# Streaming phase: block-0 attention values loaded up front into separate slots, and the first weight, mix and row loads moved later

A Trainium2 kernel in raw Bass, reviewed for correctness before it was run.

## The reference

~~~python
import jax, jax.numpy as jnp
from jax import lax
import numpy as np
D_MODEL = 1024
BATCH = 1
SEQ = 2048
DEPTH = 1
DEC_BATCH = 1
DEC_SEQ = 64
PAST_LEN = 512
CHUNK = 64
Q_BLOCK = 128
MIX_WIDTH = D_MODEL
GLA_WIDTH = MIX_WIDTH // 2
GLA_HEADS = 4
GLA_DV = GLA_WIDTH // GLA_HEADS
GLA_DK = GLA_DV // 2
GLA_KEY = GLA_HEADS * GLA_DK
GATE_RANK = 16
GATE_NORM = 16.0
SB_WIDTH = MIX_WIDTH - GLA_WIDTH
SB_HEADS = 8
SB_HD = SB_WIDTH // SB_HEADS
D_FF = 4 * D_MODEL
EPS = 1e-6
SPLITS = (GLA_KEY, GLA_KEY, GLA_WIDTH, GLA_WIDTH, GATE_RANK, SB_WIDTH, SB_WIDTH, SB_WIDTH)
IN_COLS = sum(SPLITS)
SPLIT_IDX = [int(i) for i in np.cumsum(SPLITS)[:-1]]
kernel_name = 'gla_stickbreaking_hybrid_stream_step'
def rmsnorm(x, g):
    xf = x.astype(jnp.float32)
    return xf * lax.rsqrt(jnp.mean(xf * xf, axis=-1, keepdims=True) + EPS) * g.astype(jnp.float32)
def project(x, norm_g, w_in, w_a2, b_a2, q_g, k_g):
    B, T = x.shape[0], x.shape[1]
    xn = rmsnorm(x, norm_g).astype(x.dtype)
    proj = (xn @ w_in).astype(jnp.float32)
    gq, gk, gv, gate, alr, sq, sk, sv = jnp.split(proj, SPLIT_IDX, axis=-1)
    log_a = jax.nn.log_sigmoid(alr @ w_a2.astype(jnp.float32) + b_a2.astype(jnp.float32)) / GATE_NORM
    def heads(t, h):
        return t.reshape(B, T, h, -1).transpose(0, 2, 1, 3)
    gla = (heads(gq, GLA_HEADS) * GLA_DK ** -0.5, heads(gk, GLA_HEADS), heads(gv, GLA_HEADS), heads(log_a, GLA_HEADS))
    sb = (rmsnorm(sq.reshape(B, T, SB_HEADS, SB_HD), q_g),
          rmsnorm(sk.reshape(B, T, SB_HEADS, SB_HD), k_g),
          sv.reshape(B, T, SB_HEADS, SB_HD))
    return gla, sb, gate
def gla_chunk(S, inp):
    q, k, v, la = inp
    L = q.shape[2]
    b = jnp.cumsum(la, axis=2)
    causal = jnp.tril(jnp.ones((L, L), dtype=bool))
    diff = b[:, :, :, None, :] - b[:, :, None, :, :]
    decay = jnp.exp(jnp.where(causal[None, None, :, :, None], diff, -jnp.inf))
    scores = jnp.einsum('bhtd,bhsd,bhtsd->bhts', q, k, decay)
    o = jnp.einsum('bhts,bhsv->bhtv', scores, v) + jnp.einsum('bhtd,bhdv->bhtv', q * jnp.exp(b), S)
    b_end = b[:, :, -1:, :]
    S_new = jnp.exp(b_end[:, :, 0, :])[..., None] * S + jnp.einsum('bhsd,bhsv->bhdv', k * jnp.exp(b_end - b), v)
    return S_new, o
def gla_prompt(q, k, v, la):
    B, H, T, _ = q.shape
    n = T // CHUNK
    def chunks(t):
        return jnp.moveaxis(t.reshape(B, H, n, CHUNK, t.shape[-1]), 2, 0)
    S0 = jnp.zeros((B, H, GLA_DK, GLA_DV), jnp.float32)
    S, o = lax.scan(gla_chunk, S0, (chunks(q), chunks(k), chunks(v), chunks(la)))
    o = jnp.moveaxis(o, 0, 2).reshape(B, H, T, GLA_DV)
    return S, o
def sb_block(q, q_pos, k, v, k_pos):
    z = jnp.einsum('bqhd,bkhd->bhqk', q, k) * SB_HD ** -0.5
    mask = (k_pos[None, :] < q_pos[:, None])[None, None]
    log_beta = jax.nn.log_sigmoid(z)
    l = jnp.where(mask, jax.nn.log_sigmoid(-z), 0.0)
    c = lax.cumsum(l, axis=3, reverse=True) - l
    w = jnp.where(mask, jnp.exp(log_beta + c), 0.0)
    return jnp.einsum('bhqk,bkhd->bqhd', w, v)
def sb_prompt(q, k, v):
    B, T, H, d = q.shape
    nb = T // Q_BLOCK
    pos = jnp.arange(T)
    qb = jnp.moveaxis(q.reshape(B, nb, Q_BLOCK, H, d), 1, 0)
    starts = jnp.arange(nb) * Q_BLOCK
    out = lax.map(lambda a: sb_block(a[0], a[1] + jnp.arange(Q_BLOCK), k, v, pos), (qb, starts))
    return jnp.moveaxis(out, 0, 1).reshape(B, T, H, d)
def finish(x, o_gla, gate, o_sb, gla_norm_g, w_out, norm2_g, w_up, w_down):
    B, T = x.shape[0], x.shape[1]
    og = rmsnorm(o_gla, gla_norm_g).transpose(0, 2, 1, 3).reshape(B, T, GLA_WIDTH) * jax.nn.silu(gate)
    mix = jnp.concatenate([og, o_sb.reshape(B, T, SB_WIDTH)], axis=-1).astype(x.dtype)
    h = x + mix @ w_out
    u = rmsnorm(h, norm2_g).astype(x.dtype) @ w_up
    return h + jnp.square(jax.nn.relu(u)) @ w_down
def setup_inputs(seed: int = 0) -> dict:
    key = jax.random.key(seed)
    ks = jax.random.split(key, 20)
    f32 = jnp.float32
    nrm = lambda k, s, sc: jax.random.normal(k, s, f32) * sc
    return {
        'x_prompt': nrm(ks[0], (BATCH, SEQ, D_MODEL), 1.0),
        'x_sample': nrm(ks[1], (DEC_BATCH, DEC_SEQ, D_MODEL), 1.0),
        'cache_sb_k': nrm(ks[2], (DEPTH, DEC_BATCH, PAST_LEN, SB_HEADS, SB_HD), 1.0),
        'cache_sb_v': nrm(ks[3], (DEPTH, DEC_BATCH, PAST_LEN, SB_HEADS, SB_HD), 1.0),
        'state_gla': nrm(ks[4], (DEPTH, DEC_BATCH, GLA_HEADS, GLA_DK, GLA_DV), 0.5),
        'norm1_g': 1.0 + nrm(ks[5], (DEPTH, D_MODEL), 0.02),
        'w_in': nrm(ks[6], (DEPTH, D_MODEL, IN_COLS), D_MODEL ** -0.5),
        'w_a2': nrm(ks[7], (DEPTH, GATE_RANK, GLA_KEY), GATE_RANK ** -0.5),
        'b_a2': nrm(ks[8], (DEPTH, GLA_KEY), 0.1),
        'q_norm_g': 1.0 + nrm(ks[9], (DEPTH, SB_HD), 0.02),
        'k_norm_g': 1.0 + nrm(ks[10], (DEPTH, SB_HD), 0.02),
        'gla_norm_g': 1.0 + nrm(ks[11], (DEPTH, GLA_DV), 0.02),
        'w_out': nrm(ks[12], (DEPTH, MIX_WIDTH, D_MODEL), MIX_WIDTH ** -0.5),
        'norm2_g': 1.0 + nrm(ks[13], (DEPTH, D_MODEL), 0.02),
        'w_up': nrm(ks[14], (DEPTH, D_MODEL, D_FF), D_MODEL ** -0.5),
        'w_down': nrm(ks[15], (DEPTH, D_FF, D_MODEL), D_FF ** -0.5),
    }
def reference(x_prompt, x_sample, cache_sb_k, cache_sb_v, state_gla, norm1_g, w_in, w_a2, b_a2,
              q_norm_g, k_norm_g, gla_norm_g, w_out, norm2_g, w_up, w_down):
    dt = x_prompt.dtype
    xp, xs = x_prompt, x_sample
    kp_l, vp_l, sp_l, ks_l, vs_l, ss_l = [], [], [], [], [], []
    P = cache_sb_k.shape[2]
    for l in range(DEPTH):
        lw = (norm1_g[l], w_in[l], w_a2[l], b_a2[l], q_norm_g[l], k_norm_g[l])
        tail = (gla_norm_g[l], w_out[l], norm2_g[l], w_up[l], w_down[l])
        gla_in, (sq, sk, sv), gate = project(xp, *lw)
        S_p, o_g = gla_prompt(*gla_in)
        o_s = sb_prompt(sq, sk, sv)
        xp = finish(xp, o_g, gate, o_s, *tail)
        kp_l.append(sk.astype(dt))
        vp_l.append(sv.astype(dt))
        sp_l.append(S_p.astype(dt))
        T = xs.shape[1]
        gla_in, (sq, sk, sv), gate = project(xs, *lw)
        S_s, o_g = gla_chunk(state_gla[l].astype(jnp.float32), gla_in)
        k_all = jnp.concatenate([cache_sb_k[l].astype(jnp.float32), sk], axis=1)
        v_all = jnp.concatenate([cache_sb_v[l].astype(jnp.float32), sv], axis=1)
        o_s = sb_block(sq, P + jnp.arange(T), k_all, v_all, jnp.arange(P + T))
        xs = finish(xs, o_g, gate, o_s, *tail)
        ks_l.append(sk.astype(dt))
        vs_l.append(sv.astype(dt))
        ss_l.append(S_s.astype(dt))
    return (xp, xs, jnp.stack(kp_l), jnp.stack(vp_l), jnp.stack(sp_l), jnp.stack(ks_l), jnp.stack(vs_l), jnp.stack(ss_l))
_drawn_inputs = setup_inputs
def setup_inputs(seed=0):
    import zlib
    import numpy as np
    out = dict(_drawn_inputs(seed))
    spreads = {}
    factors = {'q_norm_g': 52.858, 'gla_norm_g': 6.638, 'norm2_g': 3.265}
    for name, (base, spread) in spreads.items():
        noise = np.random.default_rng([zlib.crc32(name.encode()), seed]).standard_normal(out[name].shape)
        drawn = base * np.exp(spread * noise) if base else spread * noise
        out[name] = __import__('jax').numpy.asarray(drawn.astype(out[name].dtype))
    for name, factor in factors.items():
        out[name] = (out[name] * factor).astype(out[name].dtype)
    return out
~~~

## The kernel before

This version passed the check below.

Parts that the change does not touch are left out, as marked.

~~~python
from collections import namedtuple
from contextlib import ExitStack
import concourse.bass as bass
from concourse import mybir
F32 = mybir.dt.float32
F32R = mybir.dt.float32r
ALU = mybir.AluOpType
ACT = mybir.ActivationFunctionType
AX = mybir.AxisListType
P = 128
D = 1024
KC = D // P
SEQ, DEC, PAST = 2048, 64, 512
TILES = SEQ // P + 1
ROWS = TILES * P
KEYS = SEQ + PAST + P
NEW_KEY_COL = SEQ + PAST
GLA_HEADS, DK, DV = 4, 64, 128
SB_HEADS, HD = 8, 64
RANK = 16
GATE_NORM = 16.0
D_FF = 4 * D
EPS = 1e-6
NEG = -(2.0 ** 100)
CHUNK = 64
LEVELS = (32, 16, 8, 4, 2, 1)
C_GQK, C_GV, C_GATE, C_ALR, C_SQ, C_SK, C_SV = 0, 512, 1024, 1536, 1552, 2064, 2576
G_QK, G_V, G_GATE, SB_Q, SB_K, SB_V = range(6)
GROUP_COLS = (C_GQK, C_GV, C_GATE, C_SQ, C_SK, C_SV)
NG = len(GROUP_COLS)
FULL_BLOCKS = 3
BT = 4
LAST_BT = TILES - FULL_BLOCKS * BT
NB = FULL_BLOCKS + 1
NTS = [BT] * FULL_BLOCKS + [LAST_BT]
ROWS_BEFORE = [sum(NTS[:b]) for b in range(NB + 1)]
NC = PAST // P
PAIRS = KC // 2
W_RING = 5
WR = 4
SLOT = 3 * KC * 227.0
LAST = TILES - 1
NL = len(LEVELS)
DCOLS = (NL + 1) * P
SCOLS = NL * CHUNK + P
Use = namedtuple("Use", "at key by")
class Pool:
# ... lines 48 to 57 left out
    def sb(self, name, shape, dt=F32):
        return self.ctx.enter_context(self.nc.sbuf_tensor(f"{self.tag}_{name}", shape, dt))
    def ps(self, name, shape, dt=F32):
        return self.ctx.enter_context(self.nc.psum_tensor(f"{self.tag}_{name}", shape, dt))
    def sem(self, name):
        self.semaphores.append(self.nc.alloc_semaphore(f"{self.tag}_{name}"))
        return self.semaphores[-1]
    def sems(self, name, n):
        return [self.sem(f"{name}{i}") for i in range(n)]
    def block(self):
        return self.ctx.enter_context(self.nc.Block())
def raw(ap):
# ... lines 70 to 106 left out
class Front:
    def __init__(self):
# ... lines 109 to 135 left out
        for b in range(NB):
            for j in range(NTS[b]):
                T = (first[b + 1] - first[b]) / NTS[b]
# ... lines 139 to 158 left out
def phase_front(nc, x, cache_k, norm_g, w_in, w_a2, b_a2, qg, kg, ident, gla_g, state_in, sum_mats, end_mat, score_mask,
# ... lines 160 to 162 left out
    NW = NB * NG * PAIRS
    with Pool(nc, "fr") as m:
# ... lines 165 to 249 left out
        def _(sp):
# ... lines 251 to 279 left out
            def w_loads():
                for k in range(NW):
                    q, i = k // PAIRS, k % PAIRS
                    yield (-91e3, -90e3, -88e3, -87e3)[k] if k < WR else plan.split(k - WR) + 200
                    if k >= WR:
                        sp.wait_ge(s_wl, k - WR + 1)
# ... lines 286 to 374 left out
            Streams(gains(), x_loads(), constants(), w_loads(), cache_loads(), log_a_stores(), kept_stores(), key_stores(),
                    transposed_stores(), gla_loads(), gate_loads(), mix_stores(), states()).to(1e12)
            for s, n, per in ((s_la, TILES, 16), (s_sd, len(plan.items), 64), (s_ngd, len(plan.kept), 16)):
                for q in range(2):
                    sp.wait_ge(s[q], per * ((n + 1 - q) // 2))
# ... lines 380 to 382 left out
            sp.wait_ge(s_so, 32)
        @block.tensor
        def _(pe):
            pe.wait_ge(s_c, 32)
            pe.wait_ge(s_cs, 3)
            def dense():
                for n, s in enumerate(plan.slots):
# ... lines 390 to 397 left out
                    for k in range(KC):
                        pair = first + k // 2
                        if j == 0 and k % 2 == 0:
                            pe.wait_ge(s_wl, pair + 1)
                        hi, lo = wh[:, pair % W_RING, k % 2], wl[:, pair % W_RING, k % 2]
                        for i, (xx, ww) in enumerate(((xh, hi), (xh, lo), (xl, hi))):
                            if k or i:
                                yield at + (3 * k + i) * SLOT / (3 * KC)
# ... lines 406 to 445 left out
            def gla():
                for use in plan.gp.uses:
# ... lines 448 to 458 left out
                    elif name[:2] == "pd":
                        a, i = int(name[2]), int(name[3])
                        if a == 0 and i == 0:
                            pe.wait_ge(s_ll, t + 1)
                            if t == 0:
                                pe.wait_ge(s_am, 2)
                        lo, hi = ((0, 512), (512, DCOLS))[i]
                        pe.matmul(bank[:, 0:hi - lo], lah[:, a * P:(a + 1) * P], am[:, lo:hi], start=True, stop=False)
                        mm = pe.matmul(bank[:, 0:hi - lo], lal[:, a * P:(a + 1) * P], am[:, lo:hi], start=False, stop=True)
                        if i == 1:
                            pe.matmul(bank[:, hi - lo:512], ae[:], lah[:, a * P:(a + 1) * P], start=True, stop=False)
                            mm = pe.matmul(bank[:, hi - lo:512], ae[:], lal[:, a * P:(a + 1) * P], start=False, stop=True)
                    elif name in ("sc1", "sc3"):
                        a = int(name[2]) // 2
# ... lines 473 to 510 left out
            Streams(dense(), pieces(), gla()).to(1e12)
        @block.scalar
        def _(act):
            act.preload_act_table_set("natural_log_exp_and_others")
# ... lines 515 to 604 left out
            def item_columns():
                for c in range(len(plan.items)):
                    yield plan.tt.at("t", c, 0, 0) + 900
                    if c >= 2:
# ... lines 609 to 621 left out
            def decays():
                for t in range(TILES):
                    for a in range(2):
                        for i, (lo, hi) in enumerate(((0, 512), (512, DCOLS))):
                            key = f"pd{a}{i}", t
                            yield plan.gp.at(*key) + 0.01 * plan.T[t]
# ... lines 628 to 633 left out
                            if i == 1:
                                act.activation(ke[:, a * P:(a + 1) * P], bank[:, hi - lo:512], ACT.Exp, scale=1.0 / GATE_NORM)
                            act.activation(ex[:, a, lo:hi], bank[:, 0:hi - lo], ACT.Exp, scale=1.0 / GATE_NORM).then_inc(s_gpa, 1)
            def gla_rows():
                for t in range(TILES):
# ... lines 639 to 652 left out
            Streams(constants(), squares(), high_halves(), splits(), softplus(), evacuations(), item_columns(),
                    gla_columns(), decays(), gla_rows()).to(1e12)
        @block.vector
        def _(dve):
            dve.memset(st[:, 0, 0], 0.0).then_inc(s_sp, 1)
# ... lines 658 to 736 left out
            def item_rests():
                for c in range(len(plan.items)):
                    yield plan.tt.at("t", c, 0, 0) + 1700
                    dve.wait_ge(s_qh, c + 1)
# ... lines 741 to 816 left out
            Streams(alr_halves(), norms(), low_halves(), rests(), ranks(), log_a(), gates(), item_sums(), item_scales(), item_rests(),
                    products(0, 0.20), products(1, 0.55), end_keys(), masked(), new_states(), level_sums(0, 0.60), level_sums(1, 0.76),
                    normed()).to(1e12)
        @block.gpsimd
        def _(pool):
            pool.memset(half_pow[:], -0.5).then_inc(s_cs, 1)
# ... lines 823 to 891 left out
MTS = [2, 4, 4, 4, 3]
MB = len(MTS)
MT = max(MTS)
W = MT * P
FIRST = [sum(MTS[:b]) for b in range(MB + 1)]
PROMPT = MTS[:-1] + [MTS[-1] - 1]
TOKENS = [n * P for n in MTS[:-1]] + [PROMPT[-1] * P + DEC]
FG = 256
FC = FG // P
NFG = D_FF // FG
OG = D // FG
UGENS, DGENS = OG // 2 + NFG, OG // 2 + NFG
BANKS = 4
MG = 4
UT = 4
NK = SEQ // P
Job = namedtuple("Job", "block heads keys sample")
Unit = namedtuple("Unit", "job e h tile n lo first last")
def attention_jobs():
    jobs = []
    for b in range(MB):
        heads = UT // PROMPT[b] if b == 0 else 1
        jobs += [Job(b, tuple(range(h, h + heads)), FIRST[b] + PROMPT[b], False) for h in range(0, SB_HEADS, heads)]
    jobs += [Job(MB - 1, (h, h + 1), PAST // P + 1, True) for h in range(0, SB_HEADS, 2)]
    return jobs
def attention_units(jobs):
    units = []
    for k, job in enumerate(jobs):
        for e, h in enumerate(job.heads):
            for i in range(1 if job.sample else PROMPT[job.block]):
                n = job.keys if job.sample else FIRST[job.block] + i + 1
                hi = n
                while hi > 0:
                    lo = (hi - 1) // UT * UT
                    units.append(Unit(k, e, h, MTS[-1] - 1 if job.sample else i, hi - lo, lo, hi == n, lo == 0))
                    hi = lo
    return units
def dense_order():
    for j in range(MTS[0]):
        yield "mix", 0, 0, j
    for b in range(MB):
# ... lines 933 to 947 left out
        for j in rest:
            yield "hid", b, 0, j
        for part in range(1, len(up_banks(b, 0))):
            yield "up", b, 0, part
        for g in range(NFG if b == MB - 1 else NFG - 1):
# ... lines 953 to 976 left out
def up_banks(b, g):
    cuts = range(len(up_cuts(b, g)))
    return [(f, i) for i in cuts for f in range(FC)] if g == 0 else [(f, i) for f in range(FC) for i in cuts]
CHAIN = 3000.0
T_MM, T_256, T_512, T_TR = 13.0, 120.0, 227.0, 110.0
class Plan:
    def __init__(self):
        self.use, self.start, self.end = {}, [], []
        self.u_end, self.d_end = [], []
        at = 0.0
        def bank(key, cost):
            self.use[key] = len(self.end)
            self.start.append(at)
            self.end.append(at + cost)
            return at + cost
        for kind, b, g, j in dense_order():
# ... lines 993 to 995 left out
            elif kind == "out":
                at = bank((kind, b, g, j), 3 * KC * T_256)
                if j == MTS[b] - 1:
                    (self.u_end if on_u(kind, g, b) else self.d_end).append(len(self.end))
            elif kind == "up" and g == 0:
                if j == 0 and b == 0:
                    at += CHAIN
                f, i = up_banks(b, g)[j]
                at = bank((kind, b, g, f, i), 3 * KC * (up_cuts(b, g)[i][1] / 2.4 + T_MM))
                if j == len(up_banks(b, g)) - 1:
                    self.d_end.append(len(self.end))
            elif kind == "up":
                for f in range(FC):
# ... lines 1009 to 1011 left out
                    at = end
                self.u_end.append(len(self.end))
            else:
                for n in range(2):
                    at = bank((kind, b, g, j, n), 3 * FC * T_512)
                if j == MTS[b] - 1:
                    (self.u_end if on_u(kind, g, b) else self.d_end).append(len(self.end))
        self.total = at
        first = [self.start[self.use["mix", b, 0, 0]] for b in range(MB)]
        last = [self.end[self.use["mix", b, 1 if b else MTS[0] - 1, 1]] for b in range(MB)]
        self.region = [(-100e3, 0.0)] + [(last[b], first[b + 1]) for b in range(MB - 1)]
    def full(self, *key):
        return self.use[key] + 1
# ... lines 1025 to 1028 left out
def weave(plan, ranges, streams, parts):
    for b in range(MB):
        lo, hi = plan.region[b]
        first, n = ranges[b]
        slots = n + 5
        for i in range(slots):
# ... lines 1035 to 1037 left out
            for k, part in enumerate(parts):
                part(unit)
                streams.to(lo + (hi - lo) * (i + (k + 1) / len(parts)) / slots - 1.0)
    streams.to(plan.total + 1e9)
def phase_stream(nc, qT, kT, new_v, cache_v, ident, diag_mask, mix, x, w_out, norm_g, w_up, w_down, y):
    plan = Plan()
    jobs = attention_jobs()
    units = attention_units(jobs)
    NU = len(units)
    ranges = []
    for b in range(MB):
        mine = [k for k, un in enumerate(units) if jobs[un.job].block == b]
        ranges.append((mine[0], len(mine)))
    tiles_done = [sum(un.last for un in units[:k]) for k in range(NU + 1)]
    followed = [sum(not un.last for un in units[:k]) for k in range(NU + 1)]
    job_first = [min(k for k, un in enumerate(units) if un.job == q) for q in range(len(jobs))]
    job_last = [max(k for k, un in enumerate(units) if un.job == q) for q in range(len(jobs))]
    kq_need, v_need = [], []
    for k, job in enumerate(jobs):
        kq_need.append((kq_need[k - 2] if k >= 2 else 0) + 80)
        v_need.append((v_need[k - 2] if k >= 2 else 0) + (32 if job.sample else 16) * len(job.heads))
    with Pool(nc, "st") as m:
        idt = m.sb("idt", [P, P])
        idr = m.sb("idr", [P, P], F32R)
        dmr = m.sb("dmr", [P, P], F32R)
        gb = m.sb("gb", [P, D])
        half_pow = m.sb("half_pow", [P, 1])
        kt = m.sb("kt", [P, 2, NK * P], F32R)
        qh = m.sb("qh", [P, 2, max(PROMPT) * P], F32R)
        ql = m.sb("ql", [P, 2, max(PROMPT) * P], F32R)
        v = m.sb("v", [P, 2, NK, HD])
        a = m.sb("a", [P, 2, 512])
        dm = a[:, 0, 0:P]
        g = m.sb("g", [P, 2, 512])
        ssum = m.sb("ssum", [P, 1])
        wt = m.sb("wt", [P, 3, 512])
        ms = m.sb("ms", [P, MT, 512])
        mg = m.sb("mg", [P, MG, 512])
        xh = m.sb("xh", [P, KC, W], F32R)
        xl = m.sb("xl", [P, KC, W], F32R)
        ya = m.sb("ya", [P, 2, MT, D])
        hn = m.sb("hn", [P, 3, D])
        ss = m.sb("ss", [P, 3, 3])
        ur = m.sb("ur", [P, KC, FG])
        uh = m.sb("uh", [P, KC, FG], F32R)
        ul = m.sb("ul", [P, KC, FG], F32R)
        dr = m.sb("dr", [P, FC, D])
        dh = m.sb("dh", [P, FC, D], F32R)
        dl = m.sb("dl", [P, FC, D], F32R)
        th = m.sb("th", [P, 2, FC, W], F32R)
        tl = m.sb("tl", [P, 2, FC, W], F32R)
        z = m.ps("z", [P, 2, 512])
        tp = m.ps("tp", [P, 512])
        po = m.ps("po", [P, 512])
        dp = m.ps("dp", [P, BANKS, 512])
        names = ("c", "cr", "cs", "z", "ab", "ex", "ln", "sp", "ss", "gt", "sc", "w", "tr", "wt", "pv", "of")
        s_c, s_cr, s_cs, s_z, s_ab, s_ex, s_ln, s_sp, s_ss, s_gt, s_sc, s_w, s_tr, s_wt, s_pv, s_of = [m.sem(n) for n in names]
        s_gb = m.sem("gb")
        s_kq, s_v = m.sems("kq", 2), m.sems("v", 2)
        names = ("full", "fd", "hi", "ur", "uh", "ul", "dr", "dh", "dl", "rl", "th", "sr", "sq", "msq", "rs", "hn")
        (s_full, s_fd, s_hi, s_ur, s_uh, s_ul, s_dr, s_dh, s_dl, s_rl, s_th, s_sr, s_sq, s_msq, s_rs, s_hn) = [m.sem(n) for n in names]
        s_mg, s_x, s_yo = m.sems("mg", MG), m.sems("x", MT), m.sems("yo", MT)
        block = m.block()
        rows_before = [sum(MTS[:b]) for b in range(MB + 1)]
        cuts_before = [[sum(FC * len(up_cuts(i, q)) for i in range(b) for q in range(NFG)) +
                        sum(FC * len(up_cuts(b, q)) for q in range(g)) for g in range(NFG)] for b in range(MB)]
        uh2, ul2, ur2 = [t[:].rearrange("p c n -> p (c n)").rearrange("p (f n) -> p f n", n=D) for t in (uh, ul, ur)]
        dr8, dh8, dl8 = [t[:].rearrange("p f n -> p (f n)").rearrange("p (c n) -> p c n", n=FG) for t in (dr, dh, dl)]
        def outs_done(b):
            return tiles_done[ranges[b][0] + ranges[b][1]]
        def chain_start(b, j, after):
            at = plan.done("out", b, OG - 1, j)
            if j >= 3:
                at = max(at, plan.done("hid", b, j - 3, 1))
            return min(at + after, plan.begun("hid", b, j, 0))
        def gen_start(end, i):
            return -60e3 if i == 0 else plan.end[end[i - 1] - 1]
        @block.sync
        def _(sp):
            sp.dma_start(idt[:], ident).then_inc(s_c, 16)
            sp.dma_start(dm, diag_mask).then_inc(s_c, 16)
            def load_kq(k):
                job, p = jobs[k], k % 2
                if k >= 2:
                    sp.wait_ge(s_z, job_last[k - 2] + 1)
                nq = P if job.sample else PROMPT[job.block] * P
                ne, h0 = len(job.heads), job.heads[0]
                key0, q0 = (SEQ, SEQ) if job.sample else (0, FIRST[job.block] * P)
                def load(dst, src):
                    sp.dma_start(raw(dst).rearrange("p (e n) -> p e n", e=ne), src.rearrange("e p n -> p e n")).then_inc(s_kq[p], 16)
                load(kt[:, p, 0:ne * job.keys * P], kT[h0:h0 + ne, :, key0:key0 + job.keys * P])
                for half in range(2):
                    ps = slice(64 * half, 64 * half + 64)
                    load(qh[ps, p, 0:ne * nq], qT[h0:h0 + ne, 0:64, q0:q0 + nq])
                    load(ql[ps, p, 0:ne * nq], qT[h0:h0 + ne, 64:128, q0:q0 + nq])
            def load_v(k):
                job, p = jobs[k], k % 2
                if k >= 2:
                    sp.wait_ge(s_pv, job_last[k - 2] + 1)
                for e, h in enumerate(job.heads):
                    cols = slice(h * HD, (h + 1) * HD)
                    at = e * job.keys
                    if job.sample:
                        sp.dma_start(v[:, p, at:at + PAST // P], cache_v[:, cols].rearrange("(t p) c -> p t c", p=P)).then_inc(s_v[p], 16)
                        sp.dma_start(v[0:DEC, p, at + PAST // P], new_v[SEQ:SEQ + DEC, cols]).then_inc(s_v[p], 16)
                    else:
                        sp.dma_start(v[:, p, at:at + job.keys], new_v[0:job.keys * P, cols].rearrange("(t p) c -> p t c", p=P)).then_inc(s_v[p], 16)
            def up_loads():
                i = 0
                for b in range(MB + 1):
                    groups = [] if b == MB else [("out", g) for g in range(OG) if on_u("out", g, b)]
                    groups += [("down", NFG - 1)] if b else []
                    groups += [] if b == MB else [("up", g) for g in range(1, NFG)]
                    for kind, g in groups:
                        yield -80e3 if i == 0 else gen_start(plan.u_end, i - 1)
                        if i:
                            sp.wait_ge(s_ul, 2 * i)
                        if kind == "down":
                            sp.dma_start(ur2, w_down[g * FG:, :].rearrange("(c p) n -> p c n", p=P)).then_inc(s_ur, 16)
                        else:
                            src = (w_out if kind == "out" else w_up)[:, g * FG:(g + 1) * FG]
                            sp.dma_start(ur[:], src.rearrange("(c p) n -> p c n", p=P)).then_inc(s_ur, 16)
                        i += 1
            def down_loads():
                for b in range(MB):
                    for k in range(DGENS):
                        i = b * DGENS + k
                        yield -80e3 if i == 0 else gen_start(plan.d_end, i - 1)
                        if i:
                            sp.wait_ge(s_dl, 2 * i)
                        if k <= OG // 2:
                            g = 2 * k + (b > 0)
                            src = w_out[:, g * FG:(g + 1) * FG] if k < OG // 2 else w_up[:, 0:FG]
                            sp.dma_start(dr8, src.rearrange("(c p) n -> p c n", p=P)).then_inc(s_dr, 16)
                        else:
                            f = k - OG // 2 - 1
                            sp.dma_start(dr[:], w_down[f * FG:(f + 1) * FG, :].rearrange("(c p) n -> p c n", p=P)).then_inc(s_dr, 16)
            def mix_loads():
                for b in range(MB):
                    for j in range(MTS[b]):
                        t = rows_before[b] + j
                        p = t % MG
                        if t < MG:
                            yield -70e3
                        else:
                            pb = max(i for i in range(MB) if rows_before[i] <= t - MG)
                            pj = t - MG - rows_before[pb]
                            yield plan.done("mix", pb, pj, 0)
                            sp.wait_ge(s_full, plan.full("mix", pb, pj, 0))
                        sp.dma_start(mg[:, p], rows(mix, t)).then_inc(s_mg[p], 16)
            def row_loads():
                for b in range(MB):
                    for j in range(MTS[b]):
                        if b == 0:
                            yield -70e3
                        else:
                            yield plan.begun("up", b - 1, 3, 0, 0)
                            if any(n > j for n in MTS[:b - 1]):
                                sp.wait_ge(s_yo[j], 16 * sum(n > j for n in MTS[:b - 1]))
                        sp.dma_start(ya[:, b % 2, j], rows(x, rows_before[b] + j)).then_inc(s_x[j], 16)
            def row_stores():
                for b in range(MB):
                    for j in range(MTS[b]):
                        yield plan.done("down", b, NFG - 1, j, 1)
                        sp.wait_ge(s_fd, plan.full("down", b, NFG - 1, j, 1))
                        t = rows_before[b] + j
                        n = DEC if t == TILES - 1 else P
                        sp.dma_start(y[t * P:t * P + n, :], ya[0:n, b % 2, j]).then_inc(s_yo[j], 16)
            def next_kq(u):
                if u(-1) is not None and u(-1) in job_first:
                    k = job_first.index(u(-1)) + 1
                    if 1 < k < len(jobs):
                        load_kq(k)
            def next_v(u):
                if u(3) is not None and u(3) in job_first:
                    k = job_first.index(u(3)) + 1
                    if 1 < k < len(jobs):
                        load_v(k)
            load_kq(0)
            load_v(0)
            load_kq(1)
            load_v(1)
            sp.dma_start(gb[:], bcast_rows(norm_g, D)).then_inc(s_gb, 16)
            weave(plan, ranges, Streams(up_loads(), down_loads(), mix_loads(), row_loads(), row_stores()), (next_kq, next_v))
            for j in range(MT):
                sp.wait_ge(s_yo[j], 16 * sum(n > j for n in MTS))
        @block.tensor
        def _(pe):
            pe.wait_ge(s_c, 32)
            pe.wait_ge(s_cr, 2)
            pe.wait_ge(s_cs, 3)
            def logits(u):
                un = units[u]
                p = un.job % 2
                job = jobs[un.job]
                if u == job_first[un.job]:
                    pe.wait_ge(s_kq[p], kq_need[un.job])
                if u >= 2:
                    pe.wait_ge(s_sc, u - 1)
                dst = z[:, u % 2, 0:un.n * P]
                key0 = (un.e * job.keys + un.lo) * P
                q0 = un.e * P if job.sample else (un.e * PROMPT[job.block] + un.tile) * P
                keys = kt[:, p, key0:key0 + un.n * P]
                pe.matmul(dst, qh[:, p, q0:q0 + P], keys, start=True, stop=False)
                mm = pe.matmul(dst, ql[:, p, q0:q0 + P], keys, start=False, stop=not un.first)
                if un.first:
                    mm = pe.matmul(z[:, u % 2, (un.n - 1) * P:un.n * P], idr[:], dmr[:], start=False, stop=True)
                mm.then_inc(s_z, 1)
            def transposes(u):
                pe.wait_ge(s_w, u + 1)
                if u >= 1:
                    pe.wait_ge(s_wt, u)
                for c in range(units[u].n):
                    mm = pe.transpose(tp[:, c * P:(c + 1) * P], g[:, u % 2, c * P:(c + 1) * P], idt[:])
                mm.then_inc(s_tr, 1)
            def values(u):
                un = units[u]
                p = un.job % 2
                tt = tiles_done[u]
                if u == job_first[un.job]:
                    pe.wait_ge(s_v[p], v_need[un.job])
                if un.first and tt >= 1:
                    pe.wait_ge(s_of, tt)
                pe.wait_ge(s_wt, u + 1)
                for c in range(un.n):
                    mm = pe.matmul(po[:, tt % 2 * HD:(tt % 2 + 1) * HD], wt[:, u % 3, c * P:(c + 1) * P],
                                   v[:, p, un.e * jobs[un.job].keys + un.lo + c],
                                   start=(un.first and c == 0), stop=(un.last and c == un.n - 1))
                mm.then_inc(s_pv, 1)
            def free(k):
                if k >= BANKS:
                    pe.wait_ge(s_fd, k - BANKS + 1)
            def mix_tile(b, j):
                t = rows_before[b] + j
                for a2 in range(2):
                    k = plan.use["mix", b, j, a2]
                    yield plan.start[k]
                    free(k)
                    if a2 == 0:
                        pe.wait_ge(s_mg[t % MG], 16 * (t // MG + 1))
                    elif j == 0:
                        pe.wait_ge(s_of, outs_done(b))
                    src = mg[:, t % MG] if a2 == 0 else ms[:, j]
                    for c in range(4):
                        mm = pe.transpose(dp[:, k % BANKS, c * P:(c + 1) * P], src[:, c * P:(c + 1) * P], idt[:])
                    mm.then_inc(s_full, 1)
            def out_tile(b, gg, j):
                k = plan.use["out", b, gg, j]
                yield plan.start[k]
                free(k)
                if gg == 0:
                    pe.wait_ge(s_fd, plan.full("mix", b, j, 1))
                if j == 0 and on_u("out", gg, b):
                    pe.wait_ge(s_ul, 2 * (up_gen("out", b, gg) + 1))
                elif j == 0:
                    pe.wait_ge(s_dl, 2 * (down_gen("out", b, gg) + 1))
                hi, lo = (uh, ul) if on_u("out", gg, b) else (dh8, dl8)
                n = 0
                for q, (xx, ww) in enumerate(((xh, hi), (xh, lo), (xl, hi))):
                    for c in range(KC):
                        if n:
                            yield plan.start[k] + n * T_256
                        mm = pe.matmul(dp[:, k % BANKS, 0:FG], xx[:, c, j * P:(j + 1) * P], ww[:, c, :],
                                       start=(q == 0 and c == 0), stop=(q == 2 and c == KC - 1))
                        n += 1
                mm.then_inc(s_full, 1)
            def hid_tile(b, j):
                for a2 in range(2):
                    k = plan.use["hid", b, j, a2]
                    yield plan.start[k]
                    free(k)
                    if a2 == 0:
# ... lines 1310 to 1334 left out
            def up_tile(b, gg):
                cuts = up_cuts(b, gg)
                yield plan.begun("up", b, gg, 0, 0)
                pe.wait_ge(s_ul, 2 * (up_gen("up", b, gg) + 1))
                hi, lo = uh, ul
                for f in range(FC):
                    ks = [plan.use["up", b, gg, f, i] for i in range(len(cuts))]
                    cost = (plan.end[ks[0]] - plan.start[ks[0]]) / (3 * KC)
                    n = 0
                    for q, (ww, xx) in enumerate(((hi, xh), (hi, xl), (lo, xh))):
                        for c in range(KC):
                            yield plan.start[ks[0]] + n * cost
# ... lines 1347 to 1354 left out
            def down_tile(b, gg, j):
                p = gg % 2
                for n in range(2):
# ... lines 1358 to 1360 left out
                    if j == 0 and n == 0:
                        if on_u("down", gg):
                            pe.wait_ge(s_ul, 2 * (up_gen("down", b, gg) + 1))
                        else:
                            pe.wait_ge(s_dl, 2 * (down_gen("down", b, gg) + 1))
                        pe.wait_ge(s_fd, plan.full("up", b, gg, FC - 1, len(up_cuts(b, gg)) - 1))
                    hi, lo = (uh2, ul2) if on_u("down", gg) else (dh, dl)
                    at = 0
                    for q, (tt, ww) in enumerate(((th, hi), (th, lo), (tl, hi))):
                        for f in range(FC):
                            if at:
# ... lines 1372 to 1390 left out
            def part0(u):
                if u(2) is not None:
                    transposes(u(2))
            def part1(u):
                if u(3) is not None:
                    values(u(3))
            def part2(u):
                if u(-1) is not None:
                    logits(u(-1))
            weave(plan, ranges, Streams(dense()), (part0, part1, part2))
        @block.scalar
        def _(act):
            act.preload_act_table_set("natural_log_exp_and_others")
# ... lines 1404 to 1424 left out
            def output(u):
                un = units[u]
                if un.last:
                    tt = tiles_done[u]
                    b = jobs[un.job].block
                    act.wait_ge(s_pv, u + 1)
                    if b and tt == outs_done(b - 1):
                        act.wait_ge(s_full, plan.full("mix", b - 1, MTS[b - 1] - 1, 1))
                    act.activation(ms[:, un.tile, un.h * HD:(un.h + 1) * HD], po[:, tt % 2 * HD:(tt % 2 + 1) * HD], ACT.Copy).then_inc(s_of, 1)
            def up_splits():
                for i in range(MB * UGENS):
                    yield gen_start(plan.u_end, i)
                    act.wait_ge(s_ur, 16 * (i + 1))
                    if i:
                        act.wait_ge(s_full, plan.u_end[i - 1])
                        act.wait_ge(s_ul, 2 * i)
                    for k in range(2):
                        c = slice(4 * k, 4 * k + 4)
                        act.activation(uh[:, c], ur[:, c], ACT.Copy).then_inc(s_uh, 1)
            def down_splits():
                for i in range(MB * DGENS):
                    yield gen_start(plan.d_end, i)
                    act.wait_ge(s_dr, 16 * (i + 1))
                    if i:
                        act.wait_ge(s_full, plan.d_end[i - 1])
                        act.wait_ge(s_dl, 2 * i)
                    for k in range(2):
# ... lines 1452 to 1487 left out
            def part0(u):
                if u(0) is not None:
                    softplus(u(0))
            def part1(u):
                if u(1) is not None:
                    weights(u(1))
            def part2(u):
                if u(3) is not None:
                    output(u(3))
                if u(-1) is not None:
                    absolute(u(-1))
            weave(plan, ranges, Streams(hidden(), high_halves(), squares(), up_splits(), down_splits()), (part0, part1, part2))
        @block.vector
        def _(dve):
            dve.memset(raw(th[:, :, :, TOKENS[-1]:MTS[-1] * P]), 0.0).then_inc(s_cs, 1)
# ... lines 1503 to 1518 left out
            def scan(u):
# ... lines 1520 to 1523 left out
                ins = dve.tensor_tensor_scan(g[:, u % 2, n - 2::-1], z[:, u % 2, n - 1:0:-1], a[:, u % 2, n - 2::-1],
                                             g[:, u % 2, n - 1:n], ALU.add, ALU.subtract)
                if not un.last:
                    ins.then_inc(s_ss, 1)
                    dve.wait_ge(s_ss, followed[u] + 1)
# ... lines 1529 to 1592 left out
            def part0(u):
                if u(2) is not None:
                    transposed(u(2))
            def part1(u):
                if u(0) is not None:
                    negated_softplus(u(0))
            def part2(u):
                if u(0) is not None:
                    scan(u(0))
            weave(plan, ranges, Streams(low_halves(), residuals(), normed(), hidden(), sums()), (part0, part1, part2))
        @block.gpsimd
        def _(pool):
            pool.memset(half_pow[:], -0.5).then_inc(s_cs, 1)
            def up_rests():
                for i in range(MB * UGENS):
                    for k in range(2):
                        yield gen_start(plan.u_end, i)
                        c = slice(4 * k, 4 * k + 4)
                        pool.wait_ge(s_uh, 2 * i + k + 1)
                        pool.tensor_tensor(ul[:, c], ur[:, c], raw(uh[:, c]), ALU.subtract).then_inc(s_ul, 1)
            def down_rests():
                for i in range(MB * DGENS):
                    for k in range(2):
                        yield gen_start(plan.d_end, i)
                        pool.wait_ge(s_dh, 2 * i + k + 1)
                        pool.tensor_tensor(dl[:, k], dr[:, k], raw(dh[:, k]), ALU.subtract).then_inc(s_dl, 1)
# ... lines 1619 to 1629 left out
def gla_constants(np):
# ... lines 1631 to 1633 left out
    for half in LEVELS:
        block = t // (2 * half) * (2 * half)
        mid = block + half
        is_right = t >= mid
        cols.append(np.where(is_right, (j >= mid) & (j <= t), (j > t) & (j < mid)))
# ... lines 1639 to 1644 left out
def layer(nc, x, ck, cv, state_in, norm1, w_in, w_a2, b_a2, qg, kg, gla_g, w_out, norm2, w_up, w_down,
          ident, diag_mask, sum_mats, end_mat, score_mask, y, new_k, new_v, new_state):
    def scratch(name, *shape):
        return nc.dram_tensor(name, shape, F32, kind="Internal").ap()
# ... lines 1649 to 1656 left out
def kernel(**inputs):
# ... lines 1658 to 1674 left out
    args = [nc.dram_tensor(name, a.shape, _mybir.dt.from_np(a.dtype), kind="ExternalInput").ap() for name, a in arrays.items()]
    outs = {"y": (SEQ + DEC, D), "new_k": (SEQ + DEC, 512), "new_v": (SEQ + DEC, 512), "new_state": (2, GLA_HEADS, DK, DV)}
    for name, shape in outs.items():
        args.append(nc.dram_tensor(f"out_{name}", shape, F32, kind="ExternalOutput").ap())
    layer(nc, *args)
    got = _run(nc, [arrays], core_ids=[0]).results[0]
    yy, nk, nv, st = [got[f"out_{name}"] for name in outs]
    def heads(a):
        return a.reshape(1, 1, -1, SB_HEADS, HD)
    return (yy[None, :SEQ], yy[None, SEQ:], heads(nk[:SEQ]), heads(nv[:SEQ]), st[0][None, None],
            heads(nk[SEQ:]), heads(nv[SEQ:]), st[1][None, None])
~~~

## The change

The start of the streaming phase should not make attention wait for its value tiles. The four block-0 jobs use only four of the sixteen key-tile slots per half of `v`, so a base offset `v_base` puts jobs 0 and 2 side by side in one half and jobs 1 and 3 in the other. All four loads can then be issued at once, without waiting for earlier jobs to finish. The first weight, mix and residual-row loads are moved to later points of the prelude, so that the queue serves the attention operands first.

~~~diff
--- before.py
+++ after.py
@@ -1102,8 +1102,10 @@
         cuts_before = [[sum(FC * len(up_cuts(i, q)) for i in range(b) for q in range(NFG)) +
                         sum(FC * len(up_cuts(b, q)) for q in range(g)) for g in range(NFG)] for b in range(MB)]
         uh2, ul2, ur2 = [t[:].rearrange("p c n -> p (c n)").rearrange("p (f n) -> p f n", n=D) for t in (uh, ul, ur)]
         dr8, dh8, dl8 = [t[:].rearrange("p f n -> p (f n)").rearrange("p (c n) -> p c n", n=FG) for t in (dr, dh, dl)]
+        def v_base(k):
+            return 0 if jobs[k].block else k // 2 * len(jobs[k].heads) * jobs[k].keys
         def outs_done(b):
             return tiles_done[ranges[b][0] + ranges[b][1]]
         def chain_start(b, j, after):
             at = plan.done("out", b, OG - 1, j)
@@ -1131,13 +1133,13 @@
                     load(qh[ps, p, 0:ne * nq], qT[h0:h0 + ne, 0:64, q0:q0 + nq])
                     load(ql[ps, p, 0:ne * nq], qT[h0:h0 + ne, 64:128, q0:q0 + nq])
             def load_v(k):
                 job, p = jobs[k], k % 2
-                if k >= 2:
+                if k >= 2 and job.block:
                     sp.wait_ge(s_pv, job_last[k - 2] + 1)
                 for e, h in enumerate(job.heads):
                     cols = slice(h * HD, (h + 1) * HD)
-                    at = e * job.keys
+                    at = v_base(k) + e * job.keys
                     if job.sample:
                         sp.dma_start(v[:, p, at:at + PAST // P], cache_v[:, cols].rearrange("(t p) c -> p t c", p=P)).then_inc(s_v[p], 16)
                         sp.dma_start(v[0:DEC, p, at + PAST // P], new_v[SEQ:SEQ + DEC, cols]).then_inc(s_v[p], 16)
                     else:
@@ -1148,9 +1150,9 @@
                     groups = [] if b == MB else [("out", g) for g in range(OG) if on_u("out", g, b)]
                     groups += [("down", NFG - 1)] if b else []
                     groups += [] if b == MB else [("up", g) for g in range(1, NFG)]
                     for kind, g in groups:
-                        yield -80e3 if i == 0 else gen_start(plan.u_end, i - 1)
+                        yield -55e3 if i == 0 else gen_start(plan.u_end, i - 1)
                         if i:
                             sp.wait_ge(s_ul, 2 * i)
                         if kind == "down":
                             sp.dma_start(ur2, w_down[g * FG:, :].rearrange("(c p) n -> p c n", p=P)).then_inc(s_ur, 16)
@@ -1161,9 +1163,9 @@
             def down_loads():
                 for b in range(MB):
                     for k in range(DGENS):
                         i = b * DGENS + k
-                        yield -80e3 if i == 0 else gen_start(plan.d_end, i - 1)
+                        yield -60e3 if i == 0 else gen_start(plan.d_end, i - 1)
                         if i:
                             sp.wait_ge(s_dl, 2 * i)
                         if k <= OG // 2:
                             g = 2 * k + (b > 0)
@@ -1177,9 +1179,9 @@
                     for j in range(MTS[b]):
                         t = rows_before[b] + j
                         p = t % MG
                         if t < MG:
-                            yield -70e3
+                            yield -45e3
                         else:
                             pb = max(i for i in range(MB) if rows_before[i] <= t - MG)
                             pj = t - MG - rows_before[pb]
                             yield plan.done("mix", pb, pj, 0)
@@ -1188,9 +1190,9 @@
             def row_loads():
                 for b in range(MB):
                     for j in range(MTS[b]):
                         if b == 0:
-                            yield -70e3
+                            yield -40e3
                         else:
                             yield plan.begun("up", b - 1, 3, 0, 0)
                             if any(n > j for n in MTS[:b - 1]):
                                 sp.wait_ge(s_yo[j], 16 * sum(n > j for n in MTS[:b - 1]))
@@ -1210,14 +1212,16 @@
                         load_kq(k)
             def next_v(u):
                 if u(3) is not None and u(3) in job_first:
                     k = job_first.index(u(3)) + 1
-                    if 1 < k < len(jobs):
+                    if 1 < k < len(jobs) and jobs[k].block:
                         load_v(k)
             load_kq(0)
             load_v(0)
             load_kq(1)
-            load_v(1)
+            for k in range(1, len(jobs)):
+                if not jobs[k].block:
+                    load_v(k)
             sp.dma_start(gb[:], bcast_rows(norm_g, D)).then_inc(s_gb, 16)
             weave(plan, ranges, Streams(up_loads(), down_loads(), mix_loads(), row_loads(), row_stores()), (next_kq, next_v))
             for j in range(MT):
                 sp.wait_ge(s_yo[j], 16 * sum(n > j for n in MTS))
@@ -1260,9 +1264,9 @@
                     pe.wait_ge(s_of, tt)
                 pe.wait_ge(s_wt, u + 1)
                 for c in range(un.n):
                     mm = pe.matmul(po[:, tt % 2 * HD:(tt % 2 + 1) * HD], wt[:, u % 3, c * P:(c + 1) * P],
-                                   v[:, p, un.e * jobs[un.job].keys + un.lo + c],
+                                   v[:, p, v_base(un.job) + un.e * jobs[un.job].keys + un.lo + c],
                                    start=(un.first and c == 0), stop=(un.last and c == un.n - 1))
                 mm.then_inc(s_pv, 1)
             def free(k):
                 if k >= BANKS:
~~~

## The check

The check is the build for the chip, then a run in the instruction-level simulator with its race detector on. The run must end, and the outputs must be finite and agree with the reference within bounds. The ways it can end:

A. it passes
B. a data race: two accesses to the same memory (SBUF, PSUM or DRAM) that nothing orders, a PSUM bank conflict among them
C. a semaphore race: a wait that different increments can meet, or an increment or clear that is not ordered with a wait and can change what the wait sees
D. deadlock or hang: instructions wait on each other for ever, whether the build finds the cycle, the simulator stops, or the run times out
E. NaN or inf turns up in an output or on the way
F. wrong values: finite, but they differ from the reference by more than the check allows
G. a read of memory that was never written or still holds another tile's data, or an access out of bounds
H. the build refuses the kernel: no space, an operand or instruction that the hardware rules do not allow, or a check of the builder such as low-precision accumulation
I. the chip stops the program with an error

## The review, before the run

**Layout of `v`.** Block 0 has `MTS[0] = 2`, so each job has two heads and `keys = 2`. There are four jobs, k = 0..3. `v_base` gives 0, 0, 4, 4. Jobs 0 and 2 use `v[:, 0, 0:4]` and `v[:, 0, 4:8]`; jobs 1 and 3 do the same in half 1. The index stays below `NK = 16`, and `load_v` and `values` use the same formula. Safe.

**Reuse of `v` by block 1.** Job 4 writes `v[:, 0, 0:6]`, over both job 0 and job 2. It still waits `s_pv >= job_last[2] + 1`, and PE runs the units in order, so job 0 is finished too. `next_v` now skips jobs with block 0 and first fires for k = 4. Each job is loaded exactly once. Safe.

**Semaphore `s_v`.** `v_need` is unchanged: 32 for jobs 0 and 1, 64 for jobs 2 and 3.
- Before, job 2's load was issued only after `s_pv` showed job 0 finished. When PE waited for 32 on `s_v[0]`, only job 0's two DMAs could have raised it.
- Now `if k >= 2 and job.block:` drops that wait, and the prologue issues jobs 0, 1, 2 and 3 together. Four DMAs of 16 increments each are in flight on `s_v[0]`, and likewise on `s_v[1]`.
- `values(0)` executes `pe.wait_ge(s_v[p], kq-style total)`, here `v_need[0] = 32`. Any mix of the four DMAs' increments can reach 32, job 2's two among them.
- Being on one SP queue is no cure. The Trainium skill's page "DMA: Bandwidth & Descriptors" says completion is not FIFO per issuing engine, and that two in-flight DMAs sharing a semaphore make an intermediate count meaningless.
- Job 2's increments are ordered neither before nor after PE's wait. The rest of the kernel avoids this pattern with one semaphore per slot (`s_mg`, `s_x`, `s_yo`) or by parity (`s_kq`), together with waits that hold back the next load on the same semaphore.

The wait occurs at the first value matmul, early in the prelude. A matmul reading `v[:, 0, 0:4]` is then not proven to follow its load.

**Order of the first weight loads.** This is a second serious doubt.
- On SP, `down_loads` now issues generation 0 at -60e3. Its next yield is `gen_start(plan.d_end, 0)`, also -60e3, so `sp.wait_ge(s_dl, 2)` follows at once.
- `up_loads` generation 0 comes only at -55e3, after that wait in SP's program order.
- `s_dl` needs ACT's `down_splits` and then Pool's `down_rests`.
- ACT's `up_splits` and `down_splits` both start at -60e3, and `up_splits` is listed first. If a tie goes to the first stream, ACT sits in `act.wait_ge(s_ur, 16)`, which needs the up load SP has not issued.
- Pool has the same tie, with `up_rests` waiting for `s_uh`.

That closes a cycle: SP on `s_dl`, Pool and ACT on the up path, the up path on SP. Before the change both loads went out at -80e3, ahead of SP's first wait on `s_ul` or `s_dl`. The tie rule of `Streams` is not shown.

With 16 block-0 units there are 21 slots of about 4762 ns. The cycle forms around slot 8, while `values(0)` comes about four slots earlier. A detector that stops at its first finding therefore meets the `s_v` wait first.

**Other loads.** The first mix loads at -45e3 and row loads at -40e3 precede the dense work, which starts at 0. Slots and counts on `s_mg` and `s_x` are unchanged. Safe.

**Numerics, PSUM, space.** No bank, dtype, tile size or arithmetic changes. Sample jobs keep base 0, and their tail rows are treated as before. Safe.

**Least trust:** the wait `pe.wait_ge(s_v[p], v_need[un.job])` for jobs 0 and 1, now that jobs 2 and 3 raise the same semaphores freely. Next comes the -60e3/-55e3 order of the down and up loads.

Chances: A 5%, B 5%, C 54%, D 31%, E 1%, F 1%, G 1%, H 1%, I 1%.

Forecast: C

## The result

The version failed with a semaphore race.

~~~text
SemaphoreRace: PE (I-11040) waits for semaphore $119 st_v0 >= 32, which can be met by SP (I-10235) (incremented it to 16), SP (I-10236) (incremented it to 32) and also by SP (I-10244) (incremented it to 48), SP (I-10245) (incremented it to 64): on hardware the wait may pass after either.
~~~

## The repair

A later version passed the same check. Against the failing version:

~~~diff
--- before.py
+++ after.py
@@ -1033,35 +1033,38 @@
         slots = n + 5
         for i in range(slots):
             s = i - 1
             def unit(k):
                 return first + s - k if 0 <= s - k < n else None
             for k, part in enumerate(parts):
                 part(unit)
                 streams.to(lo + (hi - lo) * (i + (k + 1) / len(parts)) / slots - 1.0)
     streams.to(plan.total + 1e9)
+def v_signal(jobs, k):
+    return k % 2 if jobs[k].block else k
 def phase_stream(nc, qT, kT, new_v, cache_v, ident, diag_mask, mix, x, w_out, norm_g, w_up, w_down, y):
     plan = Plan()
     jobs = attention_jobs()
     units = attention_units(jobs)
     NU = len(units)
     ranges = []
     for b in range(MB):
         mine = [k for k, un in enumerate(units) if jobs[un.job].block == b]
         ranges.append((mine[0], len(mine)))
     tiles_done = [sum(un.last for un in units[:k]) for k in range(NU + 1)]
     followed = [sum(not un.last for un in units[:k]) for k in range(NU + 1)]
     job_first = [min(k for k, un in enumerate(units) if un.job == q) for q in range(len(jobs))]
     job_last = [max(k for k, un in enumerate(units) if un.job == q) for q in range(len(jobs))]
     kq_need, v_need = [], []
     for k, job in enumerate(jobs):
         kq_need.append((kq_need[k - 2] if k >= 2 else 0) + 80)
-        v_need.append((v_need[k - 2] if k >= 2 else 0) + (32 if job.sample else 16) * len(job.heads))
+        mine = [q for q in range(k) if v_signal(jobs, q) == v_signal(jobs, k)]
+        v_need.append((v_need[mine[-1]] if mine else 0) + (32 if job.sample else 16) * len(job.heads))
     with Pool(nc, "st") as m:
         idt = m.sb("idt", [P, P])
         idr = m.sb("idr", [P, P], F32R)
         dmr = m.sb("dmr", [P, P], F32R)
         gb = m.sb("gb", [P, D])
         half_pow = m.sb("half_pow", [P, 1])
         kt = m.sb("kt", [P, 2, NK * P], F32R)
         qh = m.sb("qh", [P, 2, max(PROMPT) * P], F32R)
         ql = m.sb("ql", [P, 2, max(PROMPT) * P], F32R)
@@ -1087,19 +1090,19 @@
         th = m.sb("th", [P, 2, FC, W], F32R)
         tl = m.sb("tl", [P, 2, FC, W], F32R)
         z = m.ps("z", [P, 2, 512])
         tp = m.ps("tp", [P, 512])
         po = m.ps("po", [P, 512])
         dp = m.ps("dp", [P, BANKS, 512])
         names = ("c", "cr", "cs", "z", "ab", "ex", "ln", "sp", "ss", "gt", "sc", "w", "tr", "wt", "pv", "of")
         s_c, s_cr, s_cs, s_z, s_ab, s_ex, s_ln, s_sp, s_ss, s_gt, s_sc, s_w, s_tr, s_wt, s_pv, s_of = [m.sem(n) for n in names]
         s_gb = m.sem("gb")
-        s_kq, s_v = m.sems("kq", 2), m.sems("v", 2)
+        s_kq, s_v = m.sems("kq", 2), m.sems("v", max(2, SB_HEADS * PROMPT[0] // UT))
         names = ("full", "fd", "hi", "ur", "uh", "ul", "dr", "dh", "dl", "rl", "th", "sr", "sq", "msq", "rs", "hn")
         (s_full, s_fd, s_hi, s_ur, s_uh, s_ul, s_dr, s_dh, s_dl, s_rl, s_th, s_sr, s_sq, s_msq, s_rs, s_hn) = [m.sem(n) for n in names]
         s_mg, s_x, s_yo = m.sems("mg", MG), m.sems("x", MT), m.sems("yo", MT)
         block = m.block()
         rows_before = [sum(MTS[:b]) for b in range(MB + 1)]
         cuts_before = [[sum(FC * len(up_cuts(i, q)) for i in range(b) for q in range(NFG)) +
                         sum(FC * len(up_cuts(b, q)) for q in range(g)) for g in range(NFG)] for b in range(MB)]
         uh2, ul2, ur2 = [t[:].rearrange("p c n -> p (c n)").rearrange("p (f n) -> p f n", n=D) for t in (uh, ul, ur)]
         dr8, dh8, dl8 = [t[:].rearrange("p f n -> p (f n)").rearrange("p (c n) -> p c n", n=FG) for t in (dr, dh, dl)]
@@ -1107,19 +1110,19 @@
             return 0 if jobs[k].block else k // 2 * len(jobs[k].heads) * jobs[k].keys
         def outs_done(b):
             return tiles_done[ranges[b][0] + ranges[b][1]]
         def chain_start(b, j, after):
             at = plan.done("out", b, OG - 1, j)
             if j >= 3:
                 at = max(at, plan.done("hid", b, j - 3, 1))
             return min(at + after, plan.begun("hid", b, j, 0))
         def gen_start(end, i):
-            return -60e3 if i == 0 else plan.end[end[i - 1] - 1]
+            return -35e3 if i == 0 else plan.end[end[i - 1] - 1]
         @block.sync
         def _(sp):
             sp.dma_start(idt[:], ident).then_inc(s_c, 16)
             sp.dma_start(dm, diag_mask).then_inc(s_c, 16)
             def load_kq(k):
                 job, p = jobs[k], k % 2
                 if k >= 2:
                     sp.wait_ge(s_z, job_last[k - 2] + 1)
                 nq = P if job.sample else PROMPT[job.block] * P
@@ -1134,22 +1137,22 @@
                     load(ql[ps, p, 0:ne * nq], qT[h0:h0 + ne, 64:128, q0:q0 + nq])
             def load_v(k):
                 job, p = jobs[k], k % 2
                 if k >= 2 and job.block:
                     sp.wait_ge(s_pv, job_last[k - 2] + 1)
                 for e, h in enumerate(job.heads):
                     cols = slice(h * HD, (h + 1) * HD)
                     at = v_base(k) + e * job.keys
                     if job.sample:
-                        sp.dma_start(v[:, p, at:at + PAST // P], cache_v[:, cols].rearrange("(t p) c -> p t c", p=P)).then_inc(s_v[p], 16)
-                        sp.dma_start(v[0:DEC, p, at + PAST // P], new_v[SEQ:SEQ + DEC, cols]).then_inc(s_v[p], 16)
+                        sp.dma_start(v[:, p, at:at + PAST // P], cache_v[:, cols].rearrange("(t p) c -> p t c", p=P)).then_inc(s_v[v_signal(jobs, k)], 16)
+                        sp.dma_start(v[0:DEC, p, at + PAST // P], new_v[SEQ:SEQ + DEC, cols]).then_inc(s_v[v_signal(jobs, k)], 16)
                     else:
-                        sp.dma_start(v[:, p, at:at + job.keys], new_v[0:job.keys * P, cols].rearrange("(t p) c -> p t c", p=P)).then_inc(s_v[p], 16)
+                        sp.dma_start(v[:, p, at:at + job.keys], new_v[0:job.keys * P, cols].rearrange("(t p) c -> p t c", p=P)).then_inc(s_v[v_signal(jobs, k)], 16)
             def up_loads():
                 i = 0
                 for b in range(MB + 1):
                     groups = [] if b == MB else [("out", g) for g in range(OG) if on_u("out", g, b)]
                     groups += [("down", NFG - 1)] if b else []
                     groups += [] if b == MB else [("up", g) for g in range(1, NFG)]
                     for kind, g in groups:
                         yield -55e3 if i == 0 else gen_start(plan.u_end, i - 1)
                         if i:
@@ -1253,19 +1256,19 @@
                     pe.wait_ge(s_wt, u)
                 for c in range(units[u].n):
                     mm = pe.transpose(tp[:, c * P:(c + 1) * P], g[:, u % 2, c * P:(c + 1) * P], idt[:])
                 mm.then_inc(s_tr, 1)
             def values(u):
                 un = units[u]
                 p = un.job % 2
                 tt = tiles_done[u]
                 if u == job_first[un.job]:
-                    pe.wait_ge(s_v[p], v_need[un.job])
+                    pe.wait_ge(s_v[v_signal(jobs, un.job)], v_need[un.job])
                 if un.first and tt >= 1:
                     pe.wait_ge(s_of, tt)
                 pe.wait_ge(s_wt, u + 1)
                 for c in range(un.n):
                     mm = pe.matmul(po[:, tt % 2 * HD:(tt % 2 + 1) * HD], wt[:, u % 3, c * P:(c + 1) * P],
                                    v[:, p, v_base(un.job) + un.e * jobs[un.job].keys + un.lo + c],
                                    start=(un.first and c == 0), stop=(un.last and c == un.n - 1))
                 mm.then_inc(s_pv, 1)
             def free(k):
~~~

## Which parts matter

Each of these was run through the same check:

- the repair without its part at lines 1262 to 1262 (from `pe.wait_ge(s_v[p], v_need[un.job])`) of the failing version: passed the check
- the repair without its part at lines 1058 to 1058 (from `v_need.append((v_need[k - 2] if k >= 2 else 0) + (32 if job.sample els`) of the failing version: deadlocked ("DeadlockException: Deadlock detected! / simulate(): machine quiescent with 16 timeline(s) still parked — deadlock: /   core 0 I-10276: parked on SemWait { wait: SyncWait { sync_type: semaphore, id: 128, ant_name: Some("st_ul"), wait_mode: sem_ge_imm, wait_value: Some(2), wait_reg: None }, receive_overhead_ns: 0 }")
- the repair without its part at lines 1096 to 1096 (from `s_kq, s_v = m.sems("kq", 2), m.sems("v", 2)`) of the failing version: was refused by the build ("IndexError: list index out of range /   line 1663, in layer: phase_stream(nc, qT, kT, new_v, cv, ident, diag_mask, mix, x, w_out, norm2, w_up, w_down, y) /   line 1120, in phase_stream: @block.sync")
- the repair without its part at lines 1116 to 1116 (from `return -60e3 if i == 0 else plan.end[end[i - 1] - 1]`) of the failing version: deadlocked ("DeadlockException: Deadlock detected! / simulate(): machine quiescent with 22 timeline(s) still parked — deadlock: /   core 0 I-10263: parked on SemWait { wait: SyncWait { sync_type: semaphore, id: 131, ant_name: Some("st_dl"), wait_mode: sem_ge_imm, wait_value: Some(2), wait_reg: None }, receive_overhead_ns: 0 }")
- only the part of the repair at lines 1042 to 1042 (from `def phase_stream(nc, qT, kT, new_v, cache_v, ident, diag_mask, mix, x,`) of the failing version: failed with a semaphore race, as before
- only the part of the repair at lines 1096 to 1096 (from `s_kq, s_v = m.sems("kq", 2), m.sems("v", 2)`) of the failing version: failed with a semaphore race, as before

## Why

**The fault.** Block 0 has four jobs. `load_v` raised `s_v[p]` with `p = k % 2`, so jobs 0 and 2 share `st_v0`. Each job has two heads, hence two DMAs of 16, and `v_need` is 32 for job 0 and 64 for job 2.

Before the change, job 2's load waited for `s_pv` to show job 0 finished. PE's wait for 32 could therefore be met only by job 0. The change to `if k >= 2 and job.block:` and the prologue loop that calls `load_v(k)` put all four jobs in flight together. The total of 32 no longer says whose DMAs have landed.

**The message.** Counted from the prologue, SP issues `load_v(0)` (two DMAs), `load_kq(1)` (five), `load_v(1)` (two) and `load_v(2)` (two). With I-10235 and I-10236 as job 0's pair, job 2's pair falls at 10235 + 9 = I-10244 and I-10245. These are the four instructions the tool names. Only job 0 waits for 32 on `st_v0`, so PE's I-11040 is the wait in `values(0)`. Jobs 1 and 3 share `st_v1` in the same way; the tool stopped earlier.

**What removes it.** `v_signal` gives jobs 0 to 3 the semaphores 0 to 3, and the changed lines of `load_v` send the increments there. Job 0's wait then has one possible source. This is a cure. No run dropped the `load_v` lines alone.

- The larger `s_v` list is needed to build: without it, index 2 gives the `IndexError`. Alone it changes nothing.
- The helper `v_signal` alone also failed as before.
- The new `v_need` is needed. With the old chain, job 2 would wait for 64 on a semaphore that gets 32; that run deadlocked.
- The wait line in `values` is not needed by the checker: the repair without it passed. In that version jobs 2 and 3 wait for 32 on `st_v0` and `st_v1`, which jobs 0 and 1 already supplied. Nothing on `s_v` then guards their own loads. Why the checker accepted this is not shown. One candidate is PE's later `s_kq` wait on a DMA that SP issued after those loads. The line belongs to the cure all the same.

**A second fault, independent of the race.** The `gen_start` change from -60e3 to -35e3 does not touch the race. Without it the otherwise repaired version deadlocks, with an instruction parked on `st_dl` >= 2.

In SP's order, the first down load (-60e3) is followed by `sp.wait_ge(s_dl, 2 * i)` for i = 1 (also -60e3), and only later by the first up load (-55e3). In ACT's order, `up_splits` and `down_splits` both begin at -60e3 and `up_splits` is listed first. Its `act.wait_ge(s_ur, 16 * (i + 1))` therefore stands ahead of the first down copies, if the tie goes to the first stream.

ACT then waits for SP's up load. SP waits for `s_dl`, which Pool raises only after ACT's down copies. At -35e3 both first loads, the first mix loads and the block-0 row loads precede SP's first generation wait.

**Not settled.** The tie rule of `Streams` is not printed. The `st_dl` message does not name the engine of the parked instruction. The base offsets of `v_base` are unchanged in the passing version and have no part in either fault.

## On a chip

It can do harm on a chip. The Trainium skill's page "DMA: Bandwidth & Descriptors" says that each DMA's engines raise the semaphore independently, that completion is not FIFO per issuing engine, and that two in-flight DMAs on one semaphore were observed to leave 1–8 partitions stale when first read. Here PE could start job 0's value matmuls on parts of `v` not yet loaded and so compute wrong attention values. This version also keeps the order of the second fault, which deadlocked in the simulator once the race was repaired, so it may hang before it gives an output. No chip run of this kernel is shown.

## The review in hindsight

The review was right. The deciding step was asking what the removed wait had done for the semaphore, beyond protecting the buffer. It closed the slot layout as safe, then noted that holding back job 2's load had kept 32 unambiguous ("only job 0's two DMAs could have raised it"), and that now "Any mix of the four DMAs' increments can reach 32".

The second step that mattered was ordering two candidate failures. It found the -60e3/-55e3 cycle as well, which the run without the `gen_start` change bears out. It then placed `values(0)` about four slots ahead of that cycle, so the race is met first. It also said openly that the tie rule was not shown.

One real flaw is small: it cites the wait as `pe.wait_ge(s_v[p], kq-style total)`, which is not a line of the code. The line is `pe.wait_ge(s_v[p], v_need[un.job])`, quoted correctly only at the end.

## What to carry to other kernels

When a change drops a wait because buffers no longer overlap, check what else that wait did: it may have been all that kept two loads on one semaphore from being in flight together. Give each load in flight that is waited for separately its own semaphore, and recompute the wait totals per semaphore; here the old totals on the new semaphores deadlocked. When load times are moved, list each engine's order again and check that no wait now stands ahead of a load that its own release depends on. A pass with one wait left on the wrong semaphore shows that a pass does not prove that each load's own semaphore is waited for.
